# A change to a kernel

A Trainium2 kernel in raw Bass. Each change is traced through the code before it is run; then its result is given, and at the end why.

## The inputs

From the reference program:

~~~python
D_MODEL = 1024
BATCH = 1
SEQ = 256
DEPTH = 2
GRID_W = 64
CTX_LEN = 256
NORM_EPS = 1e-6
ROPE_BASE = 10000.0
DEEPNORM_ALPHA = (2.0 * DEPTH) ** 0.25
DEEPNORM_BETA = (8.0 * DEPTH) ** -0.25
MLA_HEADS = 8
MLA_Q_LORA = 256
MLA_KV_LORA = 128
MLA_NOPE = 64
MLA_ROPE = 32
MLA_V = 64
MLA_SCALE = (MLA_NOPE + MLA_ROPE) ** -0.5
DN_HEADS = 8
DN_HEAD_DIM = 64
DN_WIDTH = DN_HEADS * DN_HEAD_DIM
DN_CONV = 5
DN_CHUNK = 64
GQA_HEADS = 8
GQA_KV_HEADS = 2
GQA_GROUP = GQA_HEADS // GQA_KV_HEADS
GQA_HEAD_DIM = 64
GQA_SCALE = GQA_HEAD_DIM ** -0.5
WINDOW = 128
Q_BLOCK = 128
N_EXPERTS = 64
TOP_K = 8
N_GROUPS = 8
TOPK_GROUPS = 4
EXPERT_DIM = 256
SHARED_DIM = 256
ROUTED_SCALE = 2.5
EXPERT_BLOCK = 128
IN_SIZES = (MLA_Q_LORA, MLA_KV_LORA, MLA_ROPE,
            3 * DN_WIDTH, 2 * DN_HEADS, 2 * DN_HEADS, DN_WIDTH,
            GQA_HEADS * GQA_HEAD_DIM, GQA_KV_HEADS * GQA_HEAD_DIM, GQA_KV_HEADS * GQA_HEAD_DIM,
            3 * D_MODEL)
D_IN = sum(IN_SIZES)
~~~

The reference program's inputs, by name, type and shape:

~~~text
x: float32 [1, 256, 1024]
c: float32 [1, 1024]
ctx: float32 [1, 256, 1024]
c_ctx: float32 [1024]
w_ada: float32 [2, 1024, 6144]
b_ada: float32 [2, 6144]
w_in: float32 [2, 1024, 6336]
mla_q_norm: float32 [2, 256]
mla_kv_norm: float32 [2, 128]
w_uq: float32 [2, 256, 768]
w_ukv: float32 [2, 128, 1024]
dn_conv: float32 [2, 5, 1536]
dn_a_log: float32 [2, 2, 8]
dn_dt_bias: float32 [2, 2, 8]
dn_norm: float32 [2, 64]
gqa_sink: float32 [2, 8]
w_o_mla: float32 [2, 512, 1024]
w_o_dn: float32 [2, 512, 1024]
w_o_gqa: float32 [2, 512, 1024]
w_out: float32 [2, 1024, 1024]
ln1_g: float32 [2, 1024]
ln1_b: float32 [2, 1024]
w_router: float32 [2, 1024, 64]
router_bias: float32 [2, 64]
w_exp_gate: float32 [2, 64, 1024, 256]
w_exp_up: float32 [2, 64, 1024, 256]
w_exp_down: float32 [2, 64, 256, 1024]
w_sh_gate: float32 [2, 1024, 256]
w_sh_up: float32 [2, 1024, 256]
w_sh_down: float32 [2, 256, 1024]
ln2_g: float32 [2, 1024]
ln2_b: float32 [2, 1024]
~~~

## The kernel

This version passes the check below. Parts that the changes do not touch are left out, as marked.

~~~python
from contextlib import ExitStack
import numpy as np
import concourse.bass as bass
from concourse import mybir
F32 = mybir.dt.float32
I32 = mybir.dt.int32
ALU = mybir.AluOpType
ACT = mybir.ActivationFunctionType
AX = mybir.AxisListType
P = 128
D = 1024
KT = D // P
DEPTH = 2
SEG = 256
T = 2 * SEG
NT = T // P
EPS = 1e-6
# ... lines 18 to 20 left out
H = 8
# ... lines 22 to 30 left out
NE, TOPK, NG, TOPG = 64, 8, 8, 4
FE = 256
ROUTED_SCALE = 2.5
# ... lines 34 to 48 left out
ZCH = [(0, 0, 416), (1952, 416, 512), (2464, 928, 512), (2976, 1440, 288)]
ZW = 1728
# ... lines 51 to 82 left out
        for f, nm in ((np.cos, "cos"), (np.sin, "sin")):
# ... lines 84 to 117 left out
        self.eng, self.sem, self.n = eng, sem, 0
    def add(self, ins):
        ins.then_inc(self.sem, 1)
        self.n += 1
    def sync(self):
        self.eng.wait_ge(self.sem, self.n)
    def run(self, ins):
        self.add(ins)
        self.sync()
def trunk(nc, a, out, depth=DEPTH):
    with ExitStack() as ctx:
# ... lines 129 to 132 left out
        def sem(name):
            if name not in taken:
                taken[name] = shared[len(taken)]
            return taken[name]
        def own_sem(name):
            return ctx.enter_context(nc.semaphore(name))
        X = sb("X", [P, NT, D])
        UT = sb("UT", [P, KT, T])
        CB = sb("CB", [P, NCONST])
        BIG = sb("BIG", [P, 27904 + 3 * 4096])
        AR = BIG[:, 0:27904]
# ... lines 144 to 152 left out
        PS = ctx.enter_context(nc.psum_tensor("PS", [P, 8, 512], F32))
        mod_d = nc.dram_tensor("mod_d", [DEPTH, 2, 6 * D], F32).ap()
        u_d = nc.dram_tensor("u_d", [T, D], F32).ap()
# ... lines 156 to 160 left out
        ident = cst("ident")
        def ar(off, *dims):
            n = int(np.prod(dims))
            v = AR[:, off:off + n]
            if len(dims) == 1:
                return v
            names = "abcde"[:len(dims)]
            return v.rearrange(f"p ({' '.join(names)}) -> p {' '.join(names)}", **{c: k for c, k in zip(names[1:], dims[1:])})
        def sm(off, *dims):
            n = int(np.prod(dims))
            v = SM[:, off:off + n]
            if len(dims) == 1:
                return v
            names = "abcde"[:len(dims)]
            return v.rearrange(f"p ({' '.join(names)}) -> p {' '.join(names)}", **{c: k for c, k in zip(names[1:], dims[1:])})
# ... lines 176 to 181 left out
        s_wfree = own_sem("s_wfree")
        plan, where = [], {}
        def use(key, moves):
            where[key] = len(plan)
            plan.append(moves)
        def by_k(w, n):
            return (w.rearrange("(k p) n -> p k n", p=P), w.shape[0] // P, n)
# ... lines 189 to 195 left out
        for l in range(depth):
# ... lines 197 to 205 left out
            for b, nm in enumerate(("w_o_mla", "w_o_dn", "w_o_gqa")):
                for c in range(2):
                    g0 = C_GATES + b * D + c * 512
                    use(("gate", l, b, c), [(0, *by_k(a["w_in"][l, :, g0:g0 + 512], 512))])
                use(("o", l, b), [(0, *by_k(a[nm][l], D))])
# ... lines 211 to 219 stand in the diff
        for n, moves in enumerate(plan):
            count[n % 3] += 16 * len(moves)
            ready.append(count[n % 3])
        def slot(key, off=0, *dims):
            base = RING[:, where[key] % 3, off:off + int(np.prod(dims))]
            return base.rearrange("p (k n) -> p k n", k=dims[0])
        def landed(pe, key):
            n = where[key]
            pe.wait_ge(s_slot[n % 3], ready[n])
        s_shared = [own_sem(f"s_shared{i}") for i in range(4)]
        ROUTER = AR[:, 0:KT * T].rearrange("p (k n) -> p k n", k=KT)[:, :, 0:NE]
        SHARED_GATE = UT[:, :, 0:FE]
        SHARED_UP = X[:, 0:2, :].rearrange("p t (a n) -> p (t a) n", n=FE)
        SHARED_DOWN = CB[:, P:P + 2 * D].rearrange("p (k n) -> p k n", k=2)
        def load_router_and_down(e, l):
            e.dma_start(SHARED_DOWN, a["w_sh_down"][l].rearrange("(k p) n -> p k n", p=P)).then_inc(s_shared[3], 16)
            e.dma_start(ROUTER, a["w_router"][l].rearrange("(k p) n -> p k n", p=P)).then_inc(s_shared[0], 16)
# ... lines 237 to 243 left out
        moe = {}
        later = {}
# ... lines 246 to 302 left out
        def stage_start():
            s_c, s_ct, s_cs, s_b, s_ps, s_ev, s_rt, s_mt, s_tp, s_te, s_ted = (
# ... lines 305 to 309 left out
            def act(e, ch):
# ... lines 311 to 316 left out
                for t in range(NT):
                    e.wait_ge(s_tp, 2 * t + 1)
                    for k in range(4):
                        scale, shift = modulated(t, k)
                        m = e.activation(UT[:, k, t * P:(t + 1) * P], PS[:, 2 * t % 4, k * P:(k + 1) * P], ACT.Identity, bias=shift, scale=scale)
                    m.then_inc(s_te, 1)
            def pe(e):
                def turned(t):
# ... lines 325 to 352 left out
            def dve(e, ch):
# ... lines 354 to 360 left out
                for t in range(NT):
                    e.wait_ge(s_tp, 2 * t + 2)
                    for k in range(4, 8):
                        scale, shift = modulated(t, k)
# ... lines 365 to 378 left out
        O_MLA, O_GQA, _ = OT
# ... lines 380 to 384 left out
        def stage_z(l, t0):
            s_ps, s_ea, s_ed = (sem(f"s_z_{x}") for x in ("ps", "ea", "ed"))
            s_g, s_ms, s_rt, s_cn, s_tp, s_te, s_pj, s_pe_, s_rq, s_hp, s_he = (
# ... lines 388 to 394 left out
            tmp = [ar(C0 + 1536 + 128 * i, H, 16) for i in range(4)]
# ... lines 396 to 605 left out
            s_sc, s_mx, s_ex, s_es, s_p, s_t, s_pt, s_pv, s_o = (sem(nm + x) for x in ("sc", "mx", "ex", "es", "p", "t", "pt", "pv", "o"))
# ... lines 607 to 1059 left out
        def stage_dn_scan(l, t0):
# ... lines 1061 to 1084 left out
            TT = spare(1024, 2, 2, 4, CH)
# ... lines 1086 to 1515 left out
        def ln_stats(e, ch, t, i, s_var):
            st, mv = sm(0, 2, 6), sm(16 + 4 * i, 2)
            for c in range(2):
                ch.add(e.bn_stats(st[:, c, :], X[:, t, c * 512:(c + 1) * 512]))
            ch.sync()
            ch.run(e.bn_aggr(mv, st.rearrange("p a b -> p (a b)")))
            e.tensor_scalar(mv[:, 1:2], mv[:, 1:2], EPS, None, ALU.add).then_inc(s_var, 1)
        def root(e, i, s_var, s_std):
            e.wait_ge(s_var, i + 1)
            e.activation(sm(32 + i, 1), sm(17 + 4 * i, 1), ACT.Sqrt).then_inc(s_std, 1)
        def ln_apply(e, ch, t, i, lnb, s_std):
            mv, rs = sm(16 + 4 * i, 2), sm(48 + i, 1)
            e.wait_ge(s_std, i + 1)
            ch.add(e.reciprocal(rs, sm(32 + i, 1)))
            ch.add(e.scalar_tensor_tensor(out=X[:, t, :], in0=X[:, t, :], scalar=mv[:, 0:1], in1=lnb[:, 0], op0=ALU.subtract, op1=ALU.mult))
            ch.sync()
            ch.run(e.scalar_tensor_tensor(out=X[:, t, :], in0=X[:, t, :], scalar=rs, in1=lnb[:, 1], op0=ALU.mult, op1=ALU.add))
        def stage_merge(l, t0):
            nm = f"s_mg_"
# ... lines 1535 to 1540 stand in the diff
            sq = ar(0, NT, DW)
# ... lines 1542 to 1547 left out
            LNB = ar(B0 + 4096 + 6144, 2, D)
            ty = ar(B0, 2, 512)
            up = ar(B0 + 4096 + 8192, 2, D)
            mb, u, tmp = ar(ZW * NT, 2, 2, D), ar(4096, 2, D), ar(ZW * NT + 4096, 2, D)
            n0 = t0 * P
            tiles = range(t0, NT)
# ... lines 1554 to 1556 left out
            s_xl = sem(nm + "xl")
# ... lines 1558 to 1562 left out
            def pe(e):
# ... lines 1564 to 1566 left out
                            mat, o = (cst("ident"), o_tile(t, c)) if which == 0 else (cst("rev"), o_tile(BACK[t], 1 - c))
                            m = e.matmul(PS[half(c), 4 + t, :], mat[half(c), half(c)], o[half(c)], start=which == 0, stop=which == 1)
                    m.then_inc(s_sum, 1)
                for b in range(3):
# ... lines 1571 to 1607 left out
                    e.sem_inc(s_wfree, 1)
# ... lines 1609 to 1611 left out
                for ti in range(nt + 1):
                    if ti < nt:
                        t = tiles[ti]
                        for c in range(2):
# ... lines 1616 to 1618 left out
                            if i >= 4:
                                e.wait_ge(s_ye, i - 3)
                            for k in range(KT):
                                m = e.matmul(PS[:, 4 + i % 4, :], MT[:, k, t * P:(t + 1) * P], w[c][:, k, :], start=k == 0, stop=k == KT - 1)
                            m.then_inc(s_yp, 1)
                    if ti == nt:
# ... lines 1625 to 1641 stand in the diff
                for i, t in enumerate(tiles):
# ... lines 1643 to 1645 left out
                for i, nm_ in enumerate(("ln1_g", "ln1_b")):
                    e.dma_start(LNB[:, i, :], a[nm_][l:l + 1, :].broadcast_to([P, D])).then_inc(s_ld, 16)
# ... lines 1648 to 1650 left out
                for i in range(made):
                    e.activation(gate_of(i), gate_of(i), ACT.Sigmoid).then_inc(s_sg, 1)
                for i in range(made, 3 * KT):
                    e.wait_ge(s_gp, i + 1 - made)
                    if i >= KT:
                        e.wait_ge(s_tm, i - KT + 1)
                    if i == made and more:
                        e.activation(gate_of(i)[:, 0:2 * P], gate_of(i)[:, 0:2 * P], ACT.Sigmoid)
                        e.activation(gate_of(i)[:, 2 * P:], PS[:, gate_bank(i), 2 * P:T], ACT.Sigmoid).then_inc(s_sg, 1)
                    else:
                        e.activation(gate_of(i), PS[:, gate_bank(i), n0:T], ACT.Sigmoid).then_inc(s_sg, 1)
                    if i == KT + KEPT_UNITS:
                        if l == 0:
                            e.dma_start(X[:, 0, :], a["ctx"][0][0:P, :]).then_inc(s_xl, 16)
                        else:
                            load_shared_up(e, l)
                    if i == KT - 1:
                        for j, t in enumerate(tiles):
                            e.wait_ge(s_turned, j + 1)
                            e.activation(O_DN[:, :, t * P:(t + 1) * P], PS[:, 4 + t, :].rearrange("p (j q) -> p j q", j=4), ACT.Copy).then_inc(s_dn, 1)
                        if l == DEPTH - 1:
                            load_router_and_down(e, l)
                e.wait_ge(s_op, 3 * KT)
# ... lines 1674 to 1689 stand in the diff
            def rows_stored(e):
# ... lines 1691 to 1696 stand in the diff
                def by_head(v):
                    return v.rearrange("p (h n) -> p h n", n=HD)
                def rooted(i):
                    pair = slice(t0 + i, t0 + i + 2)
# ... lines 1701 to 1708 left out
                for i, t in enumerate(tiles):
                    e.wait_ge(s_sq, i + 1)
                    ch.add(e.tensor_reduce(ss[:, t], by_head(sq[:, t]), AX.X, ALU.add))
                    if i % 2:
                        ch.sync()
                        pair = slice(t - 1, t + 1)
                        e.tensor_scalar(ss[:, pair], ss[:, pair], 1.0 / HD, EPS, ALU.mult, ALU.add).then_inc(s_ss, 1)
# ... lines 1716 to 1720 left out
                for i in range(3 * KT):
                    mt = i % KT
                    e.wait_ge(s_op, i + 1)
                    e.wait_ge(s_sg, i + 1)
# ... lines 1725 to 1730 left out
                if l == 0:
# ... lines 1732 to 1738 stand in the diff
                        o = slice(c * 512, (c + 1) * 512)
# ... lines 1740 to 1754 stand in the diff
                    if i >= 2 * KT:
# ... lines 1756 to 1761 stand in the diff
        DEST = ar(R0, NT, NE)
        RV = ar(R0 + 256, NT, NE)
        WK = sm(1000, TOPK, NT)
        M0 = R0 + 512
        XG = ar(M0, 2, 512)
# ... lines 1767 to 1774 stand in the diff
            SC, SEL, MK, EQ, CUM, TMP = (ar(Q0 + 256 * i, NT, NE) for i in (0, 1, 2, 4, 5, 7))
            W, RM, TW = (ar(M0 + 7500 + 256 * i, NT, NE) for i in range(3))
# ... lines 1777 to 1783 stand in the diff
            PAST = ar(M0 + 8844, NT, NE)
            v12, be12 = sm(274, 2), sm(276, 2)
            DU, DF = (sm(288 + 4 * NT * i, NT, FIXED) for i in range(2))
            HS = ar(Q0 + 3200, 2, FE)
            SGs = ar(Q0 + 3712, 2, FE)
            HTs = ar(Q0 + 4224, 2, 2, P)
            UPs = ar(14848, 2, FE)
            GS, RK, GMK = (sm(128 + 32 * i, NT, NG) for i in range(3))
            V8, NGT, SUM = sm(224, NT, 8), sm(256, NT), sm(260, NT)
            n64 = sm(264, 1)
            be, over, v1, v2, CATOT = (sm(268 + i, 1) for i in range(5))
            NA, CA = (ar(Q0 + 4736 + 64 * i, NE) for i in range(2))
# ... lines 1796 to 1822 stand in the diff
                    e.dma_start(blk_d.rearrange("(p c) o -> p (c o)", c=2), BEI[:, :]).then_inc(s_be, 16)
                    e.wait_ge(s_be, 16)
                    e.dma_start(EXPERT[:, :], blk_d.rearrange("p o -> o p")).then_inc(s_be, 16)
                    e.wait_ge(s_be, 32)
            later["list_there", l] = lambda e: e.wait_ge(s_be, 32)
            def pool(e, ch):
                for i in range(nt):
                    e.wait_ge(s_sg, i + 1)
                    if i >= 2:
# ... lines 1832 to 1837 stand in the diff
                    for t in tiles:
                        for t2 in range(t0, t + 1):
                            m = e.matmul(PS[:, 1, t * NE:(t + 1) * NE], cst("ones" if t2 < t else "before"), MK[:, t2, :], start=t2 == t0, stop=t2 == t)
# ... lines 1841 to 1901 stand in the diff
            def dve(e, ch):
                R = slice(t0, NT)
                def row_values():
                    for t in tiles:
                        ch.add(e.tensor_tensor_scan(RM[:, t, :], ones, MK[:, t, :], 0.0, ALU.mult, ALU.add))
                    ch.sync()
                    ch.run(e.tensor_tensor(RM[:, R], RM[:, R], MK[:, R], ALU.mult))
                    ch.run(e.tensor_scalar(RV[:, R], RM[:, R], 2.0 * T, -2.0 * (T + FAR), ALU.mult, ALU.add))
                    ch.run(e.tensor_tensor(RV[:, R], RV[:, R], cst("tokid")[:, R].rearrange("p (t o) -> p t o", o=1).broadcast_to([P, nt, NE]), ALU.add))
                def sorted_entries():
# ... lines 1912 to 1914 left out
                    ch.run(e.tensor_tensor(DF[:, R], DU[:, R], MK[:, R, 0:FIXED], ALU.mult))
# ... lines 1916 to 1921 stand in the diff
                    ch.run(e.scalar_tensor_tensor(out=CNT, in0=PS[:, 1, 256:256 + NE], scalar=1.0, in1=cst("rowsfix"), op0=ALU.subtract, op1=ALU.subtract))
# ... lines 1923 to 1937 left out
                    ch.run(e.tensor_reduce(be12, GRP2, AX.X, ALU.add))
                    ch.run(e.tensor_tensor(be12, be12, cst("listkeep"), ALU.mult))
                    ch.run(e.tensor_tensor(BEI[:, :], be12, cst("listfix"), ALU.add))
# ... lines 1941 to 1947 stand in the diff
                    ch.run(e.tensor_tensor(CA, kind(2), before(2), ALU.mult))
# ... lines 1949 to 1966 left out
                    ch.run(e.scalar_tensor_tensor(out=places, in0=cst("iota")[:, 0:turns + 1].rearrange("p (n o) -> p n o", o=1).broadcast_to([P, turns + 1, nb]), scalar=float(ENTRY),
# ... lines 1968 to 1973 stand in the diff
                for t in tiles:
# ... lines 1975 to 2005 left out
                ch.run(e.tensor_tensor(CUM[:, R], CUM[:, R], NGT[:, R].rearrange("p (t o) -> p t o", o=1).broadcast_to([P, nt, NE]), ALU.is_le))
# ... lines 2007 to 2021 stand in the diff
                    sorted_entries()
# ... lines 2023 to 2075 left out
                ch.run(e.tensor_tensor(DEST[:, R], DEST[:, R], MK[:, R], ALU.mult))
                ch.run(e.tensor_scalar(DEST[:, R], DEST[:, R], 1.0, None, ALU.subtract))
# ... lines 2078 to 2095 stand in the diff
        def stage_experts(l, t0):
            m_ = moe[l] = {k: [sem(f"s_moe_{k}{q}") for q in range(2)] for k in MOE} | moe_dma[l]
            s_own = sem("s_moe_own")
            s_tick = sem("s_moe_tick")
            m_["wl"] = [sem(f"s_moe_wl{i}") for i in range(SLOTS)]
            tiles = range(t0, NT)
# ... lines 2102 to 2111 left out
            W = expert_slots()
# ... lines 2113 to 2148 left out
            def first_rows(e, b):
                e.wait_ge(s("oh", b % 2), upto(0, b))
                if b:
                    e.wait_ge(s("ixd", 1 - b % 2), upto(0, b - 1))
                rows_of_slots(e, b)
# ... lines 2154 to 2272 left out
            def first_cleared(e):
# ... lines 2274 to 2286 left out
            def first_index(e, b):
# ... lines 2288 to 2297 left out
            def dve(e, ch):
                def results(i, b, own):
                    q = b % 2
                    e.wait_ge(s("y", q), upto(i, b, nb // 2 + 1))
                    e.wait_ge(s("sc", q), upto(i, b) * 16)
# ... lines 2303 to 2309 stand in the diff
                        q = b % 2
                        own = i * (5 * nb) + (16 + 5 * b - (b > 0))
                        one_hot(e, b + 3, DEST, BASE[:, bass.ds(i * nb + b + 3, 1)], expert_of(e, (i + (b + 3) // nb) * entries + entry_of[(b + 3) % nb]), own)
                        e.wait_ge(s("sg", q), upto(i, b))
# ... lines 2314 to 2316 left out
                        e.tensor_tensor(HB[:, q, 0:n * P].rearrange("p (k c) -> p k c", k=n), pairs_of(SGL[:, q, 0:n * P]), pairs_of(PS[half(1), 2 + q, 0:n * P]), ALU.mult).then_inc(s("h", q), 1)
                        own = own + 3
                        if b:
                            results(i, b - 1, own)
                            own = own + 1
# ... lines 2322 to 2327 stand in the diff
            hidden_done()
            for off, w in ((0, "w_exp_gate"), (2048, "w_exp_up")):
                sp.dma_start(W[:, sl, off:off + 2048], a[w][l, x].rearrange("o (p k) n -> p (o k n)", k=KT)).then_inc(wl, 16)
            down_done()
            sp.dma_start(W[:, sl, 4096:6144], a["w_exp_down"][l, x].rearrange("o (p k) n -> p (o k n)", k=2)).then_inc(wl, 16)
        def listed(sp, entry):
            return bass.ds(sp.value_load(EXPERT[0:1, bass.ds(entry, 1)], min_val=0, max_val=NE - 1), 1)
        def load_first_experts(sp, l, send_list, done):
            if l < DEPTH - 1:
                send_list()
            else:
                sp.wait_ge(s_wfree, done)
# ... lines 2340 to 2345 stand in the diff
                send_list()
        def load_experts(sp, l, done):
            m_ = moe[l]
# ... lines 2349 to 2351 left out
            if l < DEPTH - 1:
                sp.wait_ge(s_wfree, done)
# ... lines 2354 to 2367 left out
        def stage_combine(l, t0):
            more = l < depth - 1
            nm = f"s_cb_"
            s_ld, s_dg, s_sm, s_dn, s_ad, s_var, s_std, s_x, s_tp, s_te, s_ted, s_out = (
# ... lines 2372 to 2374 left out
            s_yr = [sem(f"{nm}yr{i}") for i in range(NB)]
            YR = [ar(M0 + n * KB * D if n < 2 else 15616 + (n - 2) * KB * D, KB, D) for n in range(NB)]
            GM = ar(M0 + 4876, 2, 1, D)
            LNB = ar(M0 + 7500, 2, D)
            DG = [ar(o, TOPK - KB - 1, P) for o in (M0 + 9548, M0 + 10188, M0 + 2 * KB * D)]
            tiles = range(t0, NT)
# ... lines 2381 to 2383 left out
            def diagonals(e, i):
                if i >= 3:
                    e.wait_ge(s_sm, (per - 1) * (i - 2))
                for k in range(KV, TOPK):
                    m = e.activation(DG[i % 3][:, k - KV], ident, ACT.Copy, scale=WK[:, k, tiles[i]:tiles[i] + 1])
# ... lines 2389 to 2394 stand in the diff
                    diagonals(e, i)
            moe[l]["ahead"] = ahead
# ... lines 2397 to 2409 left out
            def act(e, ch):
                if nt > 2:
                    diagonals(e, 2)
                for i, t in enumerate(tiles):
# ... lines 2414 to 2416 left out
                    if more:
                        for g in range(1 if i == nt - 1 else 2):
                            e.wait_ge(s_tp, 2 * i + g + 1)
                            for k in range(4 * g, 4 * g + 4):
                                scale, shift = modulated(t, k)
# ... lines 2422 to 2452 left out
            def dve(e, ch):
# ... lines 2454 to 2482 left out
                if more:
                    e.wait_ge(s_tp, 2 * nt)
                    t = tiles[nt - 1]
                    for k in range(4, 8):
                        scale, shift = modulated(t, k)
# ... lines 2488 to 2493 left out
        for l in range(depth):
            t0 = 0 if l < DEPTH - 1 else 2
            phase(*([("u0", stage_start)] if l == 0 else []), (f"z{l}", stage_z, l, t0), (f"matt{l}", stage_attend, l, False, t0),
                  (f"gqa{l}", stage_gqa, l, t0), (f"gatt{l}", stage_attend, l, True, t0))
            phase((f"dnp{l}", stage_dn_prep, l, t0), (f"dns{l}", stage_dn_scan, l, t0))
# ... lines 2499 to 2505 stand in the diff
            met[who] = met.get(who, 0) + 1
            e.drain().then_inc(s_bar, 1)
            e.wait_ge(s_bar, 5 * met[who])
        def send(sp, upto):
            nonlocal sent
            for n in range(sent, upto):
                if n >= 3:
                    sp.wait_ge(s_wfree, n - 2)
# ... lines 2514 to 2517 left out
        chains = {"act": Chain(nc.scalar, s_act), "dve": Chain(nc.vector, s_dve), "pool": Chain(nc.gpsimd, s_pool)}
        def run_phase(e, which, n):
# ... lines 2520 to 2526 stand in the diff
            if n == 0:
                sp.dma_start(CB[:, 0:P], a["const"][:, 0:P]).then_inc(first_loads["ident"], 16)
                send(sp, 3)
                for i in range(4):
                    sp.dma_start(X[:, i, :], (a["ctx"][0], a["x"][0])[i // 2][(i % 2) * P:(i % 2 + 1) * P, :]).then_inc(first_loads["x"][i], 16)
            for name, st in phases[n]:
                if name in stage_of_experts:
                    load_experts(sp, stage_of_experts[name], last_of[stage_of_experts[name]])
                else:
# ... lines 2536 to 2539 left out
                    if name[:-1] == "rt":
                        load_first_experts(sp, int(name[-1]), lambda: st["sp_after"](sp), last_of[int(name[-1])])
                    elif "sp_after" in st:
# ... lines 2543 to 2549 stand in the diff
                nc.all_engine_barrier(sems_to_clear=range(shared[0].num, shared[-1].num + 1))
# ... lines 2551 to 2587 left out
~~~

## The check

Each version is built for the chip and then run in the instruction-level simulator with its race detector on. The run must end, and the outputs must be finite and agree with the reference within bounds. A version can fail by a data race, a semaphore race, a deadlock, NaN or inf, wrong values, a read of memory that it has not written, or a refusal by the build. The simulator fills memory that was never written with NaN and refuses most reads of bytes that still belong to an earlier tile. The race detector takes semaphore waits and drains, with what follows from them, as order. Queue order serves between TensorE's matmuls and transposes, except in the row-tile case below; on another engine it does not order a compute instruction's write after an earlier compute instruction's read, whatever the distance. It also counts as data races, when nothing orders them, two engines on one PSUM bank and 32-partition quadrant, reads included; two matmuls from different row tiles of one tiling mode into one bank and quadrant; and two Pool instructions in which different Q7 cores both read or both write the same 16 partitions, the cores being counted from each operand's start partition. A wait on an engine's compute instruction covers its earlier compute instructions. Most reads of SBUF or PSUM bytes last written under another tensor's name are refused, padding included.

## Change 1, to the kernel above

~~~diff
--- before.py
+++ after.py
@@ -211,9 +211,8 @@
             for c in range(2):
                 use(("out", l, c), [(0, *by_k(a["w_out"][l, :, c * 512:(c + 1) * 512], 512))])
             if l < depth - 1:
-                use(("router", l), [(0, *by_k(a["w_router"][l], NE))])
                 use(("shgu", l), [(0, *by_k(a["w_sh_gate"][l], FE)), (KT * FE, *by_k(a["w_sh_up"][l], FE))])
-                use(("shd", l), [(0, *by_k(a["w_sh_down"][l], D))])
+                use(("rsd", l), [(2 * D, *by_k(a["w_router"][l], NE)), (0, *by_k(a["w_sh_down"][l], D))])
             moe_after[len(plan)] = l
         ready = []
         count = [0, 0, 0]
@@ -1535,6 +1534,7 @@
             s_gp, s_sg, s_op, s_tm, s_mt, s_ld, s_yp, s_ye, s_var, s_std, s_nx, s_next, s_t1, s_u, s_tp, s_te, s_up = (
                 sem(nm + x) for x in ("gp", "sg", "op", "tm", "mt", "ld", "yp", "ye", "var", "std", "nx", "next", "t1", "u", "tp", "te", "up"))
             s_ud = [sem(f"{nm}ud{i}") for i in range(2)]
+            s_ln = sem(nm + "ln")
             s_nw, s_sum, s_sq, s_ss, s_rt, s_z, s_o, s_turned, s_dn, s_zn = (sem(f"s_do_{x}") for x in ("nw", "sum", "sq", "ss", "rt", "z", "o", "turned", "dn", "zn"))
             nw = sm(576, HD)
             ss, rt = sm(640, NT, H), sm(672, NT, H)
@@ -1625,17 +1625,21 @@
                         e.wait_ge(s_yp, 2 * nt)
                         e.sem_inc(s_wfree, 1)
                         e.sem_inc(s_wfree, 1)
+                        e.wait_ge(s_ye, 2 * nt - 2)
+                        e.wait_ge(s_te, 2)
+                        later["first_gate_up", l](e)
                     if ti:
                         j = ti - 1
-                        e.wait_ge(s_u, j + 1)
                         for g in range(2):
                             n = 2 * j + g
+                            e.wait_ge(s_u, n + 1)
                             if n >= 4:
                                 e.wait_ge(s_te, n - 3)
                             for k in range(4):
                                 m = e.transpose(PS[:, n % 4, k * P:(k + 1) * P], u[:, j % 2, (4 * g + k) * P:(4 * g + k + 1) * P], ident)
                             m.then_inc(s_tp, 1)
             def act(e, ch):
+                later["bias", l](e)
                 e.dma_start(nw, a["dn_norm"][l:l + 1, :].broadcast_to([P, HD])).then_inc(s_nw, 16)
                 for t in tiles:
                     e.activation(zs[:, t], DZ[:, t], ACT.Silu).then_inc(s_z, 1)
@@ -1674,16 +1678,13 @@
                 modulation(e, l, (3, 4), mb, s_next, range(t0 // 2, 2))
                 for i, t in enumerate(tiles):
                     root(e, i, s_var, s_std)
-                    e.wait_ge(s_u, i + 1)
-                    if i >= 2:
-                        e.wait_ge(s_ud[i % 2], 16 * (i // 2))
-                    e.activation(up[:, i % 2, :].rearrange("p (k q) -> p k q", k=KT), u[:, i % 2, :].rearrange("p (q k) -> p k q", k=KT), ACT.Copy).then_inc(s_up, 1)
-                    e.wait_ge(s_up, i + 1)
-                    e.dma_start(u_d[t * P:(t + 1) * P, :], up[:, i % 2, :]).then_inc(s_ud[i % 2], 16)
                     for g in range(2):
                         e.wait_ge(s_tp, 2 * i + g + 1)
                         e.activation(UT[:, 4 * g:4 * g + 4, t * P:(t + 1) * P],
                                      PS[:, (2 * i + g) % 4, :].rearrange("p (k q) -> p k q", k=4), ACT.Copy).then_inc(s_te, 1)
+                    e.wait_ge(s_up, i + 1)
+                    e.dma_start(u_d[t * P:(t + 1) * P, :], up[:, i % 2, :]).then_inc(s_ud[i % 2], 16)
+            later["turned", l] = lambda e: e.wait_ge(s_te, 2 * nt)
             def sp(e):
                 if l == DEPTH - 1:
                     load_shared(e, l)
@@ -1691,6 +1692,11 @@
                 for q in range(2):
                     e.wait_ge(s_ud[q], 8 * nt)
             later["rows_stored", l] = rows_stored
+            def tail_over(e):
+                e.wait_ge(s_tp, 2 * nt)
+                e.wait_ge(s_up, nt)
+                e.wait_ge(s_ln, nt)
+            later["tail_over", l] = tail_over
             def dve(e, ch):
                 def over_heads(v):
                     return v.rearrange("p (h o) -> p h o", o=1).broadcast_to([P, H, HD])
@@ -1732,7 +1738,13 @@
                     e.wait_ge(s_xl, 16)
                 e.wait_ge(s_ld, 64 if t0 == 0 else 48)
                 e.wait_ge(s_next, 64 if t0 == 0 else 32)
+                for g in range(t0 // 2, 2):
+                    shift, scale = mb[:, g, 0, :], mb[:, g, 1, :]
+                    ch.run(e.scalar_tensor_tensor(out=tmp[:, 0, :], in0=scale, scalar=1.0, in1=LNB[:, 1], op0=ALU.add, op1=ALU.mult))
+                    ch.add(e.tensor_tensor(shift, shift, tmp[:, 0, :], ALU.add))
+                    ch.run(e.scalar_tensor_tensor(out=scale, in0=scale, scalar=1.0, in1=LNB[:, 0], op0=ALU.add, op1=ALU.mult))
                 for ti, t in enumerate(tiles):
+                    st, mv, rs = sm(0, 2, 6), sm(16 + 4 * ti, 2), sm(48 + ti, 1)
                     for c in range(2):
                         i = 2 * ti + c
                         e.wait_ge(s_yp, i + 1)
@@ -1740,15 +1752,24 @@
                         e.tensor_tensor(ty[:, i % 2, :], PS[:, 4 + i % 4, :], GM[:, t // 2, 0, o], ALU.mult).then_inc(s_ye, 1)
                         e.wait_ge(s_ye, i + 1)
                         ch.run(e.scalar_tensor_tensor(out=X[:, t, o], in0=X[:, t, o], scalar=ALPHA, in1=ty[:, i % 2, :], op0=ALU.mult, op1=ALU.add))
-                    ln_stats(e, ch, t, ti, s_var)
-                    ln_apply(e, ch, t, ti, LNB, s_std)
-                    e.scalar_tensor_tensor(out=tmp[:, ti % 2, :], in0=mb[:, t // 2, 1, :], scalar=1.0, in1=X[:, t, :],
-                                           op0=ALU.add, op1=ALU.mult).then_inc(s_t1, 1)
-                    e.wait_ge(s_t1, ti + 1)
+                        ch.add(e.bn_stats(st[:, c, :], X[:, t, o]))
+                    ch.sync()
+                    ch.run(e.bn_aggr(mv, st.rearrange("p a b -> p (a b)")))
+                    e.tensor_scalar(mv[:, 1:2], mv[:, 1:2], EPS, None, ALU.add).then_inc(s_var, 1)
+                    for c in range(2):
+                        o = slice(c * 512, (c + 1) * 512)
+                        ch.add(e.scalar_tensor_tensor(out=tmp[:, ti % 2, o], in0=X[:, t, o], scalar=mv[:, 0:1], in1=mb[:, t // 2, 1, o], op0=ALU.subtract, op1=ALU.mult))
+                    e.wait_ge(s_std, ti + 1)
+                    ch.add(e.reciprocal(rs, sm(32 + ti, 1)))
+                    ch.sync()
                     if ti >= 2:
                         e.wait_ge(s_tp, 2 * (ti - 1))
                         e.wait_ge(s_up, ti - 1)
-                    e.tensor_tensor(u[:, ti % 2, :], tmp[:, ti % 2, :], mb[:, t // 2, 0, :], ALU.add).then_inc(s_u, 1)
+                    for c in range(2):
+                        o = slice(c * 512, (c + 1) * 512)
+                        e.scalar_tensor_tensor(out=u[:, ti % 2, o], in0=tmp[:, ti % 2, o], scalar=rs, in1=mb[:, t // 2, 0, o], op0=ALU.mult, op1=ALU.add).then_inc(s_u, 1)
+                    ch.run(e.scalar_tensor_tensor(out=X[:, t, :], in0=X[:, t, :], scalar=mv[:, 0:1], in1=LNB[:, 0], op0=ALU.subtract, op1=ALU.mult))
+                    e.scalar_tensor_tensor(out=X[:, t, :], in0=X[:, t, :], scalar=rs, in1=LNB[:, 1], op0=ALU.mult, op1=ALU.add).then_inc(s_ln, 1)
             def pool(e, ch):
                 for i in range(KT, 3 * KT):
                     e.wait_ge(s_tm, i + 1)
@@ -1756,6 +1777,11 @@
                         e.wait_ge(s_mt, i - 2 * KT + 1)
                     mt = i % KT
                     e.tensor_tensor(MT[:, mt, n0:T], MT[:, mt, n0:T], TM[:, i % 2, n0:T], ALU.add).then_inc(s_mt, 1)
+                for i in range(nt):
+                    e.wait_ge(s_u, 2 * i + 2)
+                    if i >= 2:
+                        e.wait_ge(s_ud[i % 2], 16 * (i // 2))
+                    e.tensor_copy(up[:, i % 2, :].rearrange("p (k q) -> p k q", k=KT), u[:, i % 2, :].rearrange("p (q k) -> p k q", k=KT)).then_inc(s_up, 1)
             return dict(act=act, pe=pe, dve=dve, pool=pool, sp=sp)
         FS = ar(0, NT, D)
         R0 = 4096
@@ -1767,8 +1793,8 @@
         BASE = ar(M0 + 7300, NBASE * 3)
         def stage_route(l, t0):
             nm = f"s_ro_"
-            s_b, s_lg, s_sc, s_m, s_ct, s_bi, s_be, s_gp, s_sg, s_h, s_hp, s_he, s_yp, s_ye = (
-                sem(nm + x) for x in ("b", "lg", "sc", "m", "ct", "bi", "be", "gp", "sg", "h", "hp", "he", "yp", "ye"))
+            s_b, s_lg, s_lc, s_lt, s_sc, s_m, s_ct, s_bi, s_be, s_gp, s_sg, s_h, s_hp, s_he, s_yp, s_ye, s_wk = (
+                sem(nm + x) for x in ("b", "lg", "lc", "lt", "sc", "m", "ct", "bi", "be", "gp", "sg", "h", "hp", "he", "yp", "ye", "wk"))
             tiles = range(t0, NT)
             nt = len(tiles)
             Q0 = M0 + 2048
@@ -1777,7 +1803,9 @@
             PR = ar(Q0 + 2048, NT, NG, NG)
             PE_ = ar(Q0 + 2304, NT, NG, NG)
             M8 = ar(Q0 + 2560, NT, NG, 8)
-            BIAS = ar(Q0 + 2816, NE)
+            BIAS = sm(704, NE)
+            nh = nt * P // 2
+            LOGITS = ar(Q0 + 1792, nh)
             CNT, NBK, CB_, T64 = (ar(Q0 + 2880 + 64 * i, NE) for i in range(4))
             LEFT, OFFS = NBK, CB_[:, 0:len(blocks_of_turn(1))]
             GRP, CUMG, EXC, GRP2 = ar(M0 + 8268, 3 * NE), ar(M0 + 8460, 3 * NE), ar(M0 + 8652, 3 * NE), ar(M0 + 8844, 2, 3 * NE)
@@ -1796,27 +1824,30 @@
             PLA, PLB = (ar(Q0 + 4864 + 80 * i, NBASE) for i in range(2))
             def tb(v, n):
                 return v.rearrange("p (o n) -> p o n", o=1).broadcast_to([P, nt, n])
+            later["bias", l] = lambda e: e.dma_start(BIAS, a["router_bias"][l:l + 1, :].broadcast_to([P, NE])).then_inc(s_b, 16)
             def act(e, ch):
-                e.dma_start(BIAS, a["router_bias"][l:l + 1, :].broadcast_to([P, NE])).then_inc(s_b, 16)
-                e.wait_ge(s_lg, 1)
-                e.activation(SC[:, t0:NT], PS[:, 0, t0 * NE:NT * NE].rearrange("p (t n) -> p t n", t=nt), ACT.Sigmoid).then_inc(s_sc, 1)
-                for i in range(nt):
+                e.wait_ge(s_lt, 1)
+                e.activation(SC[:, t0:NT].rearrange("p (h c) n -> p h c n", h=2), PS[:, 0, 256:256 + nh].rearrange("p (c h n) -> p h c n", h=2, n=NE), ACT.Sigmoid).then_inc(s_sc, 1)
+                def gated(i):
                     e.wait_ge(s_gp, i + 1)
                     if i >= 2:
                         e.wait_ge(s_h, i - 1)
-                    e.activation(SGs[:, i % 2], PS[:, 2 + i % 2, 0:FE], ACT.Silu)
-                    e.activation(UPs[:, i % 2], PS[:, 2 + i % 2, FE:2 * FE], ACT.Copy).then_inc(s_sg, 1)
+                    e.activation(SGs[:, i % 2], PS[:, 4 + i % 2, 0:FE], ACT.Silu)
+                    e.activation(UPs[:, i % 2], PS[:, 4 + i % 2, FE:2 * FE], ACT.Copy).then_inc(s_sg, 1)
+                gated(0)
+                for i in range(nt):
+                    if i + 1 < nt:
+                        gated(i + 1)
+                    e.wait_ge(s_hp, i + 1)
+                    e.activation(HTs[:, i % 2], PS[:, 2, 0:256].rearrange("p (k q) -> p k q", k=2), ACT.Copy).then_inc(s_he, 1)
+                    for c in range(2):
+                        e.wait_ge(s_yp, 2 * i + c + 1)
+                        e.activation(FS[:, t0 + i, c * 512:(c + 1) * 512], PS[:, 6 - 3 * c, :], ACT.Copy).then_inc(s_ye, 1)
                     if t0 and i == nt - 1:
                         e.wait_ge(s_bi, 1)
                         e.dma_start(blk_d.rearrange("(p c) o -> p (c o)", c=2), BEI[:, :]).then_inc(s_be, 16)
-                    e.wait_ge(s_hp, i + 1)
-                    e.activation(HTs[:, i % 2], PS[:, 4, 0:256].rearrange("p (k q) -> p k q", k=2), ACT.Copy).then_inc(s_he, 1)
-                    if t0 and i == nt - 1:
                         e.wait_ge(s_be, 16)
                         e.dma_start(EXPERT[:, :], blk_d.rearrange("p o -> o p")).then_inc(s_be, 16)
-                    for c in range(2):
-                        e.wait_ge(s_yp, 2 * i + c + 1)
-                        e.activation(FS[:, t0 + i, c * 512:(c + 1) * 512], PS[:, 5 + c, :], ACT.Copy).then_inc(s_ye, 1)
             def sp_after(e):
                 if t0 == 0:
                     e.wait_ge(s_bi, 1)
@@ -1832,6 +1863,25 @@
                         e.wait_ge(s_hp, i - 1)
                     e.tensor_tensor(HS[:, i % 2], SGs[:, i % 2], UPs[:, i % 2], ALU.mult).then_inc(s_h, 1)
                 moe[l]["first_gathers"](e)
+            last = l == DEPTH - 1
+            wg, wu = (SHARED_GATE, SHARED_UP) if last else (slot(("shgu", l), half * KT * FE, KT, FE) for half in range(2))
+            def gate_up(e, i, halves):
+                t = t0 + i
+                if i >= 2:
+                    e.wait_ge(s_sg, i - 1)
+                for half in halves:
+                    for k in range(KT):
+                        m = e.matmul(PS[:, 4 + i % 2, half * FE:(half + 1) * FE], UT[:, k, t * P:(t + 1) * P], (wg, wu)[half][:, k, :], start=k == 0, stop=k == KT - 1)
+                if halves[-1]:
+                    m.then_inc(s_gp, 1)
+            def first_gate_up(e):
+                if last:
+                    for i in range(1, 3):
+                        e.wait_ge(s_shared[i], 16)
+                else:
+                    landed(e, ("shgu", l))
+                gate_up(e, 0, range(2))
+            later["first_gate_up", l] = first_gate_up
             def pe(e):
                 def counts():
                     e.wait_ge(s_m, 1)
@@ -1841,61 +1891,70 @@
                     for t in tiles:
                         m = e.matmul(PS[:, 1, 256:256 + NE], cst("ones"), MK[:, t, :], start=t == t0, stop=t == NT - 1)
                     m.then_inc(s_ct, 1)
-                last = l == DEPTH - 1
+                def turned_inputs(i):
+                    e.wait_ge(s_h, i + 1)
+                    if i >= 1:
+                        e.wait_ge(s_he, i)
+                    for k in range(2):
+                        m = e.transpose(PS[:, 2, k * P:(k + 1) * P], HS[:, i % 2, k * P:(k + 1) * P], ident)
+                    m.then_inc(s_hp, 1)
+                def out(i, c):
+                    e.wait_ge(s_he, i + 1)
+                    if i >= 1:
+                        e.wait_ge(s_ye, 2 * i + c - 1)
+                    for k in range(2):
+                        m = e.matmul(PS[:, 6 - 3 * c, :], HTs[:, i % 2, k, :], wd[:, k, c * 512:(c + 1) * 512], start=k == 0, stop=k == 1)
+                    m.then_inc(s_yp, 1)
+                first_rows = moe[l]["first_rows"]
+                later["turned", l](e)
+                router = ROUTER if last else slot(("rsd", l), 2 * D, KT, NE)
+                wd = SHARED_DOWN if last else slot(("rsd", l), 0, 2, D)
                 if last:
                     e.wait_ge(s_shared[0], 16)
+                    e.wait_ge(s_shared[3], 16)
                 else:
-                    landed(e, ("router", l))
-                w = slot(("router", l), 0, KT, NE) if not last else None
-                for t in tiles:
-                    for k in range(KT):
-                        m = e.matmul(PS[:, 0, t * NE:(t + 1) * NE], UT[:, k, t * P:(t + 1) * P], ROUTER[:, k, :] if last else w[:, k, :], start=k == 0, stop=k == KT - 1)
+                    landed(e, ("rsd", l))
+                for k in range(KT):
+                    for h in range(2):
+                        m = e.matmul(PS[h * NE:(h + 1) * NE, 0, 0:nh], router[:, k, :], UT[:, k, t0 * P + h * nh:t0 * P + (h + 1) * nh], start=k == 0, stop=k == KT - 1)
                 m.then_inc(s_lg, 1)
-                if last:
-                    for i in range(1, 4):
-                        e.wait_ge(s_shared[i], 16)
-                    wg, wu, wd = SHARED_GATE, SHARED_UP, SHARED_DOWN
+                e.wait_ge(s_lc, 1)
+                for c in range(nh // P):
+                    m = e.transpose(PS[:, 0, 256 + c * P:256 + (c + 1) * P], LOGITS[:, c * P:(c + 1) * P], ident)
+                m.then_inc(s_lt, 1)
+                if t0:
+                    gate_up(e, 1, range(2))
+                    turned_inputs(0)
+                    out(0, 0)
+                    counts()
+                    out(0, 1)
+                    turned_inputs(1)
+                    first_rows(e, 0)
+                    out(1, 0)
+                    first_rows(e, 1)
+                    out(1, 1)
+                    first_rows(e, 2)
                 else:
-                    e.wait_ge(s_lg, 1)
-                    e.sem_inc(s_wfree, 1)
-                    landed(e, ("shgu", l))
-                    landed(e, ("shd", l))
-                    wg, wu = slot(("shgu", l), 0, KT, FE), slot(("shgu", l), KT * FE, KT, FE)
-                    wd = slot(("shd", l), 0, 2, D)
-                for i in range(nt + 1):
-                    if i < nt:
-                        t = t0 + i
-                        if i >= 2:
-                            e.wait_ge(s_sg, i - 1)
-                        for half, ww in ((0, wg), (1, wu)):
-                            for k in range(KT):
-                                m = e.matmul(PS[:, 2 + i % 2, half * FE:(half + 1) * FE], UT[:, k, t * P:(t + 1) * P], ww[:, k, :], start=k == 0, stop=k == KT - 1)
-                        m.then_inc(s_gp, 1)
-                    if i == (0 if t0 else 1):
-                        counts()
-                    if t0 and i == 1:
-                        moe[l]["first_rows"](e, 0)
-                    if i >= 1:
-                        j = i - 1
-                        e.wait_ge(s_h, j + 1)
-                        if j >= 1:
-                            e.wait_ge(s_he, j)
-                        for k in range(2):
-                            m = e.transpose(PS[:, 4, k * P:(k + 1) * P], HS[:, j % 2, k * P:(k + 1) * P], ident)
-                        m.then_inc(s_hp, 1)
-                        if j == nt - 1:
-                            moe[l]["first_rows"](e, 1 if t0 == 0 else 2)
-                        e.wait_ge(s_he, j + 1)
-                        for c in range(2):
-                            if t0 == 0 and j == nt - 1 and c == 1:
-                                moe[l]["first_rows"](e, 2)
-                            if j >= 1:
-                                e.wait_ge(s_ye, 2 * j + c - 1)
-                            for k in range(2):
-                                m = e.matmul(PS[:, 5 + c, :], HTs[:, j % 2, k, :], wd[:, k, c * 512:(c + 1) * 512], start=k == 0, stop=k == 1)
-                            m.then_inc(s_yp, 1)
-                        if j == nt - 2:
-                            moe[l]["first_rows"](e, 0 if t0 == 0 else 1)
+                    gate_up(e, 1, range(2))
+                    turned_inputs(0)
+                    out(0, 0)
+                    out(0, 1)
+                    gate_up(e, 2, range(1))
+                    counts()
+                    gate_up(e, 2, range(1, 2))
+                    turned_inputs(1)
+                    out(1, 0)
+                    out(1, 1)
+                    gate_up(e, 3, range(2))
+                    turned_inputs(2)
+                    out(2, 0)
+                    out(2, 1)
+                    turned_inputs(3)
+                    first_rows(e, 0)
+                    out(3, 0)
+                    first_rows(e, 1)
+                    out(3, 1)
+                    first_rows(e, 2)
                 e.wait_ge(s_yp, 2 * nt)
                 if not last:
                     e.sem_inc(s_wfree, 2)
@@ -1916,6 +1975,7 @@
                     ch.run(e.tensor_scalar(DF[:, R], DF[:, R], 1.0, None, ALU.subtract))
                     moe[l]["first_one_hot"](e, 0, DF)
                     moe[l]["first_one_hot"](e, 1, DF)
+                    moe[l]["first_index"](e, 0)
                     kind = lambda j: GRP[:, j * NE:(j + 1) * NE]
                     before = lambda j: EXC[:, j * NE:(j + 1) * NE]
                     upto = lambda j: CUMG[:, (j + 1) * NE - 1:(j + 1) * NE]
@@ -1941,7 +2001,6 @@
                     ch.run(e.tensor_scalar(BEI[:, :], BEI[:, :], NE - 1, None, ALU.bitwise_and))
                     ch.run(e.tensor_copy(NPAIR[:, :], n64[0:1]))
                     e.sem_inc(s_bi, 1)
-                    moe[l]["first_index"](e, 0)
                     moe[l]["first_one_hot"](e, 2, DF)
                     ch.run(e.tensor_tensor(EXC, CUMG, GRP, ALU.subtract))
                     ch.add(e.tensor_tensor(NA, kind(1), before(1), ALU.mult))
@@ -1968,6 +2027,10 @@
                                                   in1=OFFS.rearrange("p (o b) -> p o b", o=1).broadcast_to([P, turns + 1, nb]), op0=ALU.mult, op1=ALU.add))
                     fixed = cst("blkfix")
                     ch.run(e.tensor_copy(BASE[:, 0:fixed.shape[1]], fixed))
+                e.wait_ge(s_lg, 1)
+                e.tensor_copy(LOGITS, PS[:, 0, 0:nh]).then_inc(s_lc, 1)
+                later["tail_over", l](e)
+                ch.run(e.memset(XG, 0.0))
                 e.wait_ge(s_b, 16)
                 e.wait_ge(s_sc, 1)
                 ch.run(e.tensor_tensor(SEL[:, R], SC[:, R], tb(BIAS, NE), ALU.add))
@@ -2007,15 +2070,10 @@
                 ch.run(e.tensor_tensor(EQ[:, R], EQ[:, R], CUM[:, R], ALU.mult))
                 ch.run(e.tensor_tensor(MK[:, R], MK[:, R], EQ[:, R], ALU.add))
                 e.sem_inc(s_m, 1)
+                row_values()
                 ch.run(e.tensor_tensor(W[:, R], SC[:, R], MK[:, R], ALU.mult))
-                ch.run(e.tensor_reduce(SUM[:, R], W[:, R], AX.X, ALU.add))
-                ch.run(e.reciprocal(NGT[:, R], SUM[:, R]))
-                ch.run(e.tensor_tensor(W[:, R], W[:, R], NGT[:, R].rearrange("p (t o) -> p t o", o=1).broadcast_to([P, nt, NE]), ALU.mult))
-                ch.run(e.tensor_scalar(W[:, R], W[:, R], ROUTED_SCALE, None, ALU.mult))
                 later["rows_stored", l](e)
-                ch.run(e.memset(XG, 0.0))
                 if t0:
-                    row_values()
                     moe[l]["first_cleared"](e)
                 e.wait_ge(s_ct, 1)
                 if t0:
@@ -2078,18 +2136,23 @@
                 if t0 == 0:
                     ch.run(e.tensor_copy(NPAIR[:, :], n64[0:1]))
                 if t0 == 0:
-                    row_values()
+                    moe[l]["first_cleared"](e)
                     e.wait_ge(s_be, 32)
-                    moe[l]["first_cleared"](e)
                     moe[l]["first_blocks"](e)
                 else:
                     moe[l]["first_index"](e, 2)
             def weights_of_sum(e, ch):
                 R = slice(t0, NT)
+                ch.run(e.tensor_reduce(SUM[:, R], W[:, R], AX.X, ALU.add))
+                ch.run(e.reciprocal(NGT[:, R], SUM[:, R]))
+                ch.run(e.tensor_tensor(W[:, R], W[:, R], NGT[:, R].rearrange("p (t o) -> p t o", o=1).broadcast_to([P, nt, NE]), ALU.mult))
+                ch.run(e.tensor_scalar(W[:, R], W[:, R], ROUTED_SCALE, None, ALU.mult))
                 for k in range(TOPK):
                     ch.run(e.scalar_tensor_tensor(out=TW[:, R], in0=RM[:, R], scalar=float(k + 1), in1=W[:, R], op0=ALU.is_equal, op1=ALU.mult))
                     ch.run(e.tensor_reduce(WK[:, k, R], TW[:, R], AX.X, ALU.add))
+                e.sem_inc(s_wk, 1)
             later["weights_of_sum", l] = weights_of_sum
+            later["weights_there", l] = lambda e: e.wait_ge(s_wk, 1)
             return dict(act=act, pe=pe, dve=dve, pool=pool, sp_after=sp_after)
         def expert_slots():
             return BIG[:, 27904 - 2 * 6144:27904 + 2 * 6144].rearrange("p (s n) -> p s n", s=SLOTS)
@@ -2303,7 +2366,6 @@
                     e.tensor_copy(IXS[:, q:q + 1], IXV[:, b:b + 1]).then_inc(s_own, 1)
                     e.wait_ge(s_own, own + 1)
                     e.tensor_copy(YB[:, q, 0:width_of(b)], PS[:, 5 + q, 0:width_of(b)]).then_inc(s("ye", q), 1)
-                later["weights_of_sum", l](e, ch)
                 later["list_there", l](e)
                 with e.Fori(0, pairs(e)) as i:
                     for b in range(nb):
@@ -2322,6 +2384,7 @@
                         e.wait_ge(s("ixp", 1 - q), upto(i, b + 3))
                         indices(e, b + 3, own)
                     results(i, nb - 1, own + 1)
+                later["weights_of_sum", l](e, ch)
             return dict(act=act, pe=pe, dve=dve, pool=pool)
         def load_expert(sp, l, sl, x, hidden_done=lambda: None, down_done=lambda: None):
             W, wl = expert_slots(), moe[l]["wl"][sl]
@@ -2340,6 +2403,7 @@
                 for sl in range(2, SLOTS):
                     load_expert(sp, l, sl, slice(sl, sl + 1))
             later["rows_stored", l](sp)
+            later["tail_over", l](sp)
             for sl in range(2):
                 load_expert(sp, l, sl, slice(sl, sl + 1) if l == DEPTH - 1 else listed(sp, sl))
             if l == DEPTH - 1:
@@ -2389,6 +2453,7 @@
                 m.then_inc(s_dg, 1)
             def ahead(e):
                 modulation(e, l, (5,), GM, s_ld, range(t0 // 2, 2))
+                later["weights_there", l](e)
                 for j, nm_ in enumerate(("ln2_g", "ln2_b")):
                     e.dma_start(LNB[:, j, :], a[nm_][l:l + 1, :].broadcast_to([P, D])).then_inc(s_ld, 16)
                 for i in range(2):
@@ -2499,7 +2564,8 @@
             phase((f"mrg{l}", stage_merge, l, t0), (f"rt{l}", stage_route, l, t0), (f"ex{l}", stage_experts, l, t0), (f"cb{l}", stage_combine, l, t0))
         stage_of_experts = {f"ex{l}": l for l in range(depth)}
         last_of = {l: n for n, l in moe_after.items()}
-        uses = {"u0": 4, "matt0": 10, "gatt0": 10, "z": len(ZCH) + 1, "dnp": 3, "dns": 1, "mrg": 11, "rt0": 3}
+        uses = {"u0": 4, "matt0": 10, "gatt0": 10, "z": len(ZCH) + 1, "dnp": 3, "dns": 1, "mrg": 11, "rt0": 2}
+        JOINED = ('u', 'mrg')
         sent = ended = 0
         met = {}
         def barrier(e, who):
@@ -2520,7 +2586,7 @@
             for name, st in phases[n]:
                 if which in st:
                     st[which](e, chains[which]) if which in chains else st[which](e)
-                if name[:-1] != "u":
+                if name[:-1] not in JOINED:
                     barrier(e, which)
         def run_sync(sp, n):
             nonlocal ended
@@ -2543,7 +2609,7 @@
                         st["sp_after"](sp)
                 if name == "u0":
                     sp.dma_start(CB[:, P:], a["const"][:, P:]).then_inc(s_const, 16)
-                if name[:-1] != "u":
+                if name[:-1] not in JOINED:
                     barrier(sp, "sp")
         for n in range(len(phases)):
             if n:
~~~

### Trace

1. The hunks in order.
 - Plan: `router`, `shgu`, `shd` become `shgu` and `rsd` (router at offset 2*D, down at 0).
 - Merge: adds `s_ln`. PE calls `first_gate_up` inside merge and waits `s_u` per half.
 - Merge act: starts the BIAS DMA and loses the `up` copy.
 - Merge: adds `tail_over`. LN gain and bias are folded into `mb`, u is made from un-normalised X, and X is finished afterwards with `s_ln`. Pool copies `up`.
 - Route: BIAS in SM 704, `LOGITS`, new semaphores `s_lc`, `s_lt`, `s_wk`. Shared gate/up go to banks 4,5, HT to 2, out to 6 and 3.
 - Route PE: new order, with the router weights as the stationary operand.
 - `first_index(e, 0)`, `row_values`, `memset(XG)` and `first_cleared` move earlier.
 - `weights_of_sum` moves behind the expert loop and increments `s_wk`; `ahead` waits for it.
 - `load_first_experts` adds `tail_over`. `uses["rt0"]` becomes 2 and the barrier after merge goes.

2. Ring. `rsd` takes 2048 + 8*64 = 2560 of 4096 columns, and `shgu` fills 4096. Layer 0's entries from the gates on: nine gate/o, two out, then `shgu`, `rsd`. Merge frees 11 and route ends with `sem_inc(s_wfree, 2)`, which matches `"mrg": 11, "rt0": 2`. `send` waits `s_wfree >= n - 2`: `shgu` takes the slot of the last `o`, `rsd` that of `out 0`. Both `sem_inc(s_wfree, 1)` precede `first_gate_up` on PE, so `landed(("shgu", l))` does not wait on a release behind it. Lines 2536–2539, which call `send`, are left out.

3. Merge PE tail, nt=4: y uses banks 4..7 with i=0..7. `wait_ge(s_ye, 6)` means i=0..5 have been read, so banks 4 and 5 are free for good. For nt=2, `s_ye >= 2` frees the same two. `s_te >= 2` means both halves of UT's first tile are written. Tile 0's transposes were issued at ti=1, before this wait even when nt=2. For the last layer `s_shared[1]` and `[2]` are waited here, `[0]` and `[3]` before the router. No cycle forms.

4. Folded LN. u = (x−m)·rs·g(1+s) + shift + b(1+s), the old value. In the pre-loop `tmp[:, 0]` is written with `ch.run`, read by `ch.add`, and the next `ch.run` covers that before g=1 rewrites it. Pre-loop waits are `s_ld` (64 or 48) and `s_next` (64 or 32). `tmp` (AR 11008..13056) is now written before the first `s_yp`. Could pool still read TM there? TM's address is in the left-out lines 1542–1547; the printed lines show no overlap.

5. Tile loop on DVE. `st` is rewritten only after `ch.run(bn_aggr)` of the tile before. `tmp` reads X and `mv[:, 0:1]`, both synced; the unsynced `tensor_scalar` touches only `mv[:, 1:2]`. `ch.sync()` after the reciprocal covers `tmp` and `rs`. At ti=2, `tmp[:, 0]` overwrites what tile 0's u read; tile 0's `ch.run` on X after u covers that read. u[0] at ti=2 waits `s_tp >= 2` and `s_up >= 1`, exactly tile 0's transposes and copy. X is rewritten only after the sync that covers its reads.

6. Pool and act. Pool waits `s_u >= 2i+2`, and for i=2 `s_ud[0] >= 16`. Act evacuates `s_tp` first and then waits `s_up >= i+1` for the DMA. Act's DMA 0 is issued in its trip 0, so pool's i=2 is not blocked. The copy is SBUF to SBUF, legal for Pool, and every core keeps its own partitions.

7. With the barrier gone, which route writes meet merge reads?
 - LOGITS, 6656+1792 = 8448..8704, lies on mb's g=0 scale. DVE waits `s_lg`; PE passed `s_te >= 2*nt`, which follows `s_tp` and the last u. That closes it.
 - SC at 6656, SGs at 10368 and HTs at 10880..11392 (mb and tmp) are written by act after `s_lt`, behind the same chain.
 - XG, DEST and RV (4096..5632) lie on u. DVE waits `tail_over`: `s_tp`, `s_up >= nt`, `s_ln >= nt`.
 - FS lies on 0..4096, where ROUTER (k=4 at 2048) also stands. Act waits `s_yp`, incremented by PE behind the router matmuls; the Trainium skill's TensorE page says matmuls complete in program order.
 - UPs is 14848..15360. `up` must end by 27904, so B0 is at most 13568. `ty` must avoid u, mb, tmp and FS-sized MT, so B0 is about 13056 or more, LNB starts near 23296 or later, and UPs misses `ty` and LNB.
 - Expert slots 0 and 1 (15616..27904) cover LNB and `up`: SP waits `rows_stored` and then `tail_over`.

8. Router. Two groups of 64 columns write partitions 0..63 and 64..127 of bank 0, interleaved. The Trainium skill's PSUM page has `first_mm` clear bits only in the quadrants written, so neither `start` wipes the other. Both use the same row tile (K=128). DVE copies, `s_lc`, PE transposes into columns 256.., `s_lt`, act reads: one engine at a time. For nt=4, t = 2h + c; the `(c h n)` to `p h c n` view matches SC's `(h c)`. For nt=2, c has one value.

9. Remaining banks. out(0,0) into bank 6, whose last y reader is i=6: PE has passed `s_lc`, a DVE increment behind all `s_ye` reads. Banks 2 and 3 follow `s_te >= 2*nt`. First-rows' bank is left out.

10. Route order, t0=0. Act: gated 0, 1, HT0, FS0, gated 2, HT1. gated(2) needs `s_gp` 3, after `counts`, which needs only DVE's `s_m`; DVE has SC already. gated(3) needs `s_gp` 4, issued before turned_inputs(2). out(1,c) waits `s_ye` 1 and 2. t0=2: PE's out(0,0), counts, out(0,1), turned(1), first_rows(0); `first_index(0)` on DVE needs that and nothing later. Act's `s_bi` wait stands behind out(1,1), which needs first_rows(1), reachable once one-hots 0,1 and index 0 are done. The relative order one-hot 0, 1, index 0, one-hot 2 is kept, so `s_own` values stand.

11. BIAS in SM 704..768: `rt` ends at 672+32 = 704. DVE waits `s_b` 16.

12. Late weights. W, RM and TW are 12108..12876 and must outlive the expert loop. Combine's LNB at 12108 overlaps them; its DMA stands behind `weights_there`. GM (9484..11532) misses them. Whether expert buffers touch 12108..12620 is in left-out lines 2102–2148. `ahead` previously read WK too, with WK ordered only by loop increments, so it comes after act's part of the loop; a cycle is not shown.

13. Weighing: every dropped ordering has a replacement in print. The riskiest new access is XG's memset over u, closed by `later["tail_over", l](e)`. Unseen remain W's survival, TM's place and the semaphore pool. The forecast is a pass.

Verdict before the run: it passes the check (chance of passing: 73 in 100).

### Result

The version passed the check. It also gave the right result on a Trainium2 chip.

## Why change 1 passed

A near version failed with a data race:

~~~text
RaceCondition: Single-core race (core 0)
WRITE(UT) without proper synchronization with prior op READ(UT) which is PE instruction #10476, but this WRITE is only synchronized with PE instructions through #10471.
Prior Instruction I-16638 :  PE Matmult wait:S[s_shared2]>=16 out=[dt.float32@PS_set+2048:[[4096, 128], [1, 256]]] in=[dt.float32@UT_set:[[4096, 128], [1, 256]], dt.float32@UT_set+256:[[4096, 128], [1, 128]]] start_tensor_calc=True stop_tensor_calc=False tile_size=(128, 128) tile_position=(0, 0) 
[cut]
~~~

From that version to this one:

~~~diff
--- before.py
+++ after.py
@@ -1627,4 +1627,5 @@
                         e.sem_inc(s_wfree, 1)
                         e.wait_ge(s_ye, 2 * nt - 2)
+                        e.wait_ge(s_te, 2)
                         later["first_gate_up", l](e)
                     if ti:
~~~

The place most easily broken is the shared expert's first gate/up, which this change starts inside merge while act is still filling UT. `later["first_gate_up", l](e)` reads `UT[:, k, t * P:(t + 1) * P]` for the first tile. Act writes those columns in its copies that end in `.then_inc(s_te, 1)`. PE's own transposes come earlier on its queue, but that says nothing about act's copies. `e.wait_ge(s_te, 2)` covers both halves of the first tile, and gate_up(0) reads no other tile.

The near version differs only by that line. Its message names a matmul waiting `S[s_shared2]>=16`, with output at PS+2048 (4*512, bank 4) and inputs UT+0, 256 wide, and UT+256, 128 wide. This is the last layer's gate matmul with k=0 and t=2: SHARED_GATE and the first token tile. The writer is likely act's UT copy of that tile. Its `s_tp` wait orders it only behind the transposes, and the message says PE is covered through #10471 while the read is #10476. The remaining waits, `s_ye` and `s_shared`, do not concern act's UT copies.

The deciding rule, that an access to UT needs a semaphore to order it against another engine, comes from the message and the check; the skill pages agree that engines run independently. The near version on a chip is not run.

The trace in hindsight. The forecast was right. Step 3 decided it: it tied `s_te >= 2` to "both halves of UT's first tile" and saw that tile 0's transposes precede the wait even with nt=2. The last step, however, named XG's memset as the riskiest access, not this one.

Step 7 is false in one place: "SC at 6656" is listed under "(mb and tmp)", but SC fills 6656..6912 and mb begins at 1728*4 = 6912, so it lies on neither. Step 12 is false about TW: `weights_of_sum`, now behind the expert loop, writes TW itself before reading it, so only W and RM must outlive the loop.

The pass settles for the simulator the doubts over TM's place, W and RM surviving the expert loop, and the semaphore pool. Steps 2, 4, 9 and 12 leaned on left-out lines; step 7's lower bound for B0 was a guess.

To carry over. When a stage's first matmuls are moved into the stage that still produces their input, check for a wait on the engine that writes the input buffer, covering at least the tiles read; waits for weights and for free PSUM banks need not supply it.
